# A change to a kernel

A Trainium2 kernel in Tile. Each change is traced through the code before it is run; then its result is given, and at the end why.

## The inputs

From the reference program:

~~~python
D_MODEL = 1024
BATCH = 1
SEQ = 256
DEPTH = 2
MIX_WIDTH = D_MODEL
MLA_HEADS = 8
MLA_V = (MIX_WIDTH // 2) // MLA_HEADS
MLA_NOPE = 64
MLA_ROPE = 32
MLA_Q_LORA = D_MODEL // 4
MLA_KV_LORA = D_MODEL // 8
FOX_HEADS = 8
FOX_HEAD_DIM = (MIX_WIDTH // 2) // FOX_HEADS
FOX_W = FOX_HEADS * FOX_HEAD_DIM
IN_SPLITS = (MLA_Q_LORA, MLA_KV_LORA, MLA_ROPE, FOX_W, FOX_W, FOX_W, FOX_HEADS)
IN_COLS = sum(IN_SPLITS)
Q_BLOCK = 128
ROPE_THETA = 10000.0
D_FF = D_MODEL * 7 // 2
N_EXPERTS = 8
TOP_K = 2
EPS = 1e-6
DEPTH_2 = 1
HEAD_DIM = 64
RWKV_HEADS = 8
RWKV_DIM = RWKV_HEADS * HEAD_DIM
LORA_W = 64
LORA_A = 64
LORA_G = 128
RWKV_COLS = 3 * RWKV_DIM + LORA_W + LORA_A + LORA_G
ATTN_PATTERNS = ((128, 1), (512, 4), (2048, 16))
ATTN_HEADS_PER_GROUP = 4
ATTN_HEADS = ATTN_HEADS_PER_GROUP * len(ATTN_PATTERNS)
ATTN_DIM = ATTN_HEADS * HEAD_DIM
ATTN_COLS = 3 * ATTN_DIM
ATTN_OUT_DIM = ATTN_HEADS_PER_GROUP * HEAD_DIM
ROT_DIM = HEAD_DIM // 4
ROPE_THETA_2 = 500000.0
def setup_inputs(seed=0):
    out = dict(first_inputs(seed))
    for name, value in second_inputs(seed + 1).items():
        if name != "x":
            out[name + "_2"] = value
    return out
def setup_inputs(seed=0):
    import zlib
    import numpy as np
    out = dict(_drawn_inputs(seed))
    spreads = {}
    factors = {'q_norm_g': 3.171,
     'norm1_g_2': 2.999,
     'a_gate0_2': 2.722,
     'gn_w_2': 25.458,
     'gn_b_2': 22.396,
     'q_norm_g_2': 6.99,
     'k_norm_g_2': 8.0,
     'b_merge_2': 6.474,
     'b_router_group_2': 33.715,
     'b_router_expert_2': 38.968,
     'norm2_g_2': 7.449}
    for name, (base, spread) in spreads.items():
        noise = np.random.default_rng([zlib.crc32(name.encode()), seed]).standard_normal(out[name].shape)
        drawn = base * np.exp(spread * noise) if base else spread * noise
        out[name] = jnp.asarray(drawn.astype(out[name].dtype))
    for name, factor in factors.items():
        out[name] = (out[name] * factor).astype(out[name].dtype)
    return out
~~~

## The kernel

This version passes the check below. Parts that the changes do not touch are left out, as marked.

~~~python
import itertools
import math
from contextlib import ExitStack, nullcontext
import numpy as np
import concourse.bass as bass
import concourse.tile as tile
from concourse import mybir
FT = mybir.dt.float32
FR = mybir.dt.float32r
I32 = mybir.dt.int32
AF = mybir.ActivationFunctionType
OP = mybir.AluOpType
AX = mybir.AxisListType
PSUM = bass.MemoryType.PSUM
P = 128
D = 1024
T = 256
NC = D // P
# ... lines 19 to 34 left out
def _consts():
    cols, at, n = [], {}, 0
    def put(name, a):
# ... lines 38 to 41 left out
        at[name] = (n, a.shape[1])
        n += a.shape[1]
        cols.append(a)
# ... lines 45 to 50 left out
def _consts1():
    cols, at, n = [], {}, 0
    def put(name, a):
        nonlocal n
        a = np.asarray(a, np.float32)
        at[name] = (n, a.shape[1])
        n += a.shape[1]
        cols.append(a)
# ... lines 59 to 70 left out
def _consts2():
    cols, at, n = [], {}, 0
    def put(name, a):
        nonlocal n
        a = np.asarray(a, np.float32)
        at[name] = (n, a.shape[1])
        n += a.shape[1]
        cols.append(a)
# ... lines 79 to 84 left out
def _consts4():
    cols, at, n = [], {}, 0
    def put(name, a):
        nonlocal n
        a = np.asarray(a, np.float32)
        at[name] = (n, a.shape[1])
        n += a.shape[1]
        cols.append(a)
# ... lines 93 to 108 left out
    for d in range(2):
        ms = []
        for m in (1, 2, 4, 8, 16):
            same = s32 // (2 * m) == t32 // (2 * m)
            lo, hi = (s32, t32) if d == 0 else (t32, s32)
            ms.append(same & ((lo // m) % 2 == 0) & ((hi // m) % 2 == 1))
# ... lines 115 to 118 left out
def _consts3():
    cols, at, n = [], {}, 0
    def put(name, a):
        nonlocal n
        a = np.asarray(a, np.float32)
        at[name] = (n, a.shape[1])
        n += a.shape[1]
        cols.append(a)
# ... lines 127 to 142 left out
class Ring:
# ... lines 144 to 147 left out
    def add(self, pool, slots, until=None, last=False, width=4096):
        self.sources.insert(len(self.sources) if last else 0, [pool, slots, 0, until, width])
    def plan(self, view, parts):
        self.queue.append((view, parts))
    def pump(self, limit=None):
        while self.issued < len(self.queue) and self.issued != limit:
# ... lines 154 to 162 left out
            self.live.append(view(t))
            self.held.append(src)
# ... lines 165 to 168 left out
    def free(self, n=1, at=0):
        for _ in range(n):
            self.held.pop(at)[2] -= 1
        self.pump()
class Kern:
    def __init__(self, tc, I, out, ctx):
        self.tc, self.nc, self.I, self.out, self.ctx = tc, tc.nc, I, out, ctx
        nc = self.nc
        self.const = ctx.enter_context(tc.tile_pool(name="const", bufs=1))
        self.ringp = ctx.enter_context(tc.tile_pool(name="ring", bufs=NRING))
        self.ring = Ring(nc, nc.sync)
        self.ring.add(self.ringp, NRING, width=4160)
# ... lines 181 to 200 left out
    def vector_rows(self, pool, eng, names, tag="vr"):
        rows = pool.tile([P, P], FT, name="vr", tag=tag, bufs=1)
        r, at = 0, []
        for name in names:
# ... lines 205 to 207 left out
            at.append((name, r, k, a.shape[0] if len(a.shape) > 1 else 1))
            r += k
        return rows, r, at
    def vector_cols(self, psum, rows, r, at, tag="vps"):
# ... lines 212 to 229 left out
    def start(self):
# ... lines 231 to 241 left out
        with tc.tile_pool(name="xld", bufs=2) as xp, tc.tile_pool(name="xps", bufs=2, space=PSUM) as pp:
# ... lines 243 to 255 left out
            self.load_positions(nc.sync, I["positions"], scratch)
            self.rope2 = self.c2.tile([P, 2, T], FT, tag="rope2", name="rope2")
            scratch2 = xp.tile([P, 3, T], FT, tag="rs", name="rs", bufs=2)
            self.load_positions(nc.sync, I["positions_2"], scratch2)
            self.fb = self.b1d.tile([P, 2, 8], FT, name="fb")
            nc.sync.dma_start(out=self.fb, in_=bass.AP(
                tensor=I["fox_forget_b"].tensor, offset=I["fox_forget_b"].offset, ap=[[0, P], [1, 16]]))
            self.ring.pump()
            self.vector_cols(pp, *first)
            self.ada_prep()
            for t in range(NT):
                for c0 in range(0, NC, 4):
                    ps = pp.tile([P, 4, P], FT, name="xps", tag="xps")
                    for c in range(4):
                        nc.tensor.transpose(ps[:, c], xs[t][:, (c0 + c) * P:(c0 + c + 1) * P], self.ident)
                    nc.vector.tensor_copy(self.xT[:, c0:c0 + 4, t * P:(t + 1) * P], ps)
            self.vector_cols(pp, *second)
            self.rope_table(scratch, self.c("invf1"), self.c("sgn1"), self.rope1)
            self.rope_table(scratch2, self.c("invf2"), self.c("sgn2"), self.rope2)
            self.preload(AF.Sqrt, self.rope2[:, 1])
    def stat(self, pool, ps, src, first, last, scale=1.0, tag="sq", bufs=2):
        sq = pool.tile([P, T], FT, tag=tag, name="sq", bufs=bufs)[:, :src.shape[-1]]
        self.nc.scalar.activation(sq, src, AF.Square, scale=scale)
        self.nc.tensor.matmul(ps, self.c("ones"), sq, start=first, stop=last)
    def stat_end(self, r, ps, n, eps):
        self.nc.scalar.activation(r, ps, AF.Sqrt, bias=eps, scale=1.0 / n)
        self.nc.vector.reciprocal(r, r)
    def token_stat(self, pool, sums, c, scale=1.0, tag="sq", bufs=2):
        acc, ps = sums
        sq = pool.tile([P, T], FT, tag=tag, name="sq", bufs=bufs) if c else acc
        self.nc.scalar.activation(sq, self.xT[:, c], AF.Square, scale=scale)
        one = self.c("ones")[:, 0:1]
        if c == NC - 1:
            self.token_sums(ps, acc, one, True, False)
            self.token_sums(ps, sq, one, False, True)
        elif c:
            self.nc.vector.tensor_add(acc, acc, sq)
    def token_sums(self, ps, x, w, first, last):
        for t in range(NT):
            self.nc.tensor.matmul(ps[:, t], x[:, t * P:(t + 1) * P], w, start=first and t == 0, stop=last,
                                  skip_group_check=True)
    def token_rstd(self, r, ps, n, eps):
        self.nc.scalar.activation(r, ps, AF.Sqrt, bias=eps, scale=1.0 / n)
        self.nc.vector.reciprocal(r, r)
    def spread(self, pool, ps, r, tag="ht", bufs=2):
        d = pool.tile([P, T], FT, tag=tag, name="diag", bufs=bufs)
        for t in range(NT):
            dt = d[:, t * P:(t + 1) * P]
            if t:
                self.nc.scalar.activation(dt, self.ident, AF.Copy, scale=r[:, t:t + 1])
            else:
                self.nc.vector.tensor_scalar(dt, self.ident, r[:, t:t + 1], None, op0=OP.mult)
            self.nc.tensor.matmul(ps[:, t * P:(t + 1) * P], self.c("ones"), dt, start=True, stop=True)
        return ps
    def rstd(self, pool, psum, groups, eps):
        G, vec = len(groups), self.nc.vector
        ps = psum.tile([P, G, NT, 1], FT, tag="n", name="rps", bufs=1)
        r = pool.tile([P, G, NT], FT, tag="rstd", name="rstd", bufs=2)
        for i, chunks in enumerate(groups):
            for j, ch in enumerate(chunks):
                sq = pool.tile([P, T], FT, tag="sq", name="sq", bufs=2)
                self.nc.scalar.activation(sq, ch, AF.Square)
                self.token_sums(ps[:, i], sq, self.c("ones")[:, 0:1], i == j == 0, j == len(chunks) - 1)
            self.nc.scalar.activation(r[:, i], ps[:, i, :, 0], AF.Sqrt, bias=eps, scale=1.0 / (P * len(chunks)))
        vec.reciprocal(r, r)
        ps = psum.tile([P, G, T], FT, tag="n", name="rps", bufs=1)
        return [self.spread(pool, ps[:, i], r[:, i]) for i in range(G)]
    def preload(self, func, after=None):
        if after is None:
            self.nc.scalar.activation(self.dummy, self.epst, func)
        else:
            self.nc.scalar.activation(self.dummy, after[:, 0:1], func, bias=self.epst, scale=0.0)
    def rms_mod(self, h, c, g1, shift, r):
        self.nc.vector.scalar_tensor_tensor(h[:, c], self.xT[:, c], g1[:, c:c + 1], r, op0=OP.mult, op1=OP.mult)
        self.nc.scalar.activation(h[:, c], h[:, c], AF.Identity, bias=shift[:, c:c + 1])
    def rms_mod_parts(self, *args):
        for hs in self.rms_mod_iter(*args):
            pass
        return hs
    def rms_mod_iter(self, pool, tmp, psum, g1, shift):
# ... lines 336 to 347 stand in the diff
    def split(self, hi, lo, src):
        self.nc.scalar.activation(hi, src, AF.Copy)
        self.nc.vector.tensor_tensor(lo, src, hi.bitcast(FT), op=OP.subtract)
    def split_w(self, pool, W, n0, m, bufs=4):
        K = W.shape[1]
        parts = [t[:, :K * m].rearrange("p (k m) -> p k m", k=K) for t in self.pair(pool, [P, 1024], "ws", bufs)]
        self.split(*parts, W[:, :, n0:n0 + m])
        return parts
    def product(self, ps, a, b, start, stop, **kw):
        pe = self.nc.tensor
        pe.matmul(ps, a[0], b[0], start=start, stop=False, **kw)
        pe.matmul(ps, a[0], b[1], start=False, stop=False, **kw)
        pe.matmul(ps, a[1], b[0], start=False, stop=stop, **kw)
    def shared(self, ps, i, a, b, start, stop):
        self.product(ps, a, b, start and i == 0, stop, skip_group_check=True)
    def gemm3(self, ps, w, h):
        K = w[0].shape[1]
        for k in range(K):
            self.product(ps, [x[:, k] for x in w], [x[:, k] for x in h], k == 0, k == K - 1)
    def gemm_t(self, ps, W, n0, m, h, ks=None):
        K = W.shape[1]
        for k in range(K):
            self.nc.tensor.matmul(ps, W[:, k, n0:n0 + m], h[:, k], start=(k == 0), stop=(k == K - 1))
    def ada_prep(self):
        nc = self.nc
        self.cpad = self.b1d.tile([P, NC, 32], FT, name="cpad")
        nc.vector.memset(self.cpad, 0.0)
        nc.scalar.activation(self.cpad[:, :, 0], self.vec["c"][0], AF.Silu)
        self.mod = [self.b1c.tile([P, 48], FT, name=f"mod{l}") for l in range(2)]
        self.g1 = [self.b1c.tile([P, 2, NC], FT, name=f"g1_{l}") for l in range(2)]
    def ada_step(self, *args):
        for _ in self.ada_iter(*args):
            pass
    def ada_iter(self, l, j, pool, psum, tag="g", at=0):
        nc = self.nc
# ... lines 383 to 388 stand in the diff
        self.ring.free(at=at)
        row = pool.tile([P, P], FT, tag="arow", name="arow")
        nc.scalar.activation(row, ps[:, :P], AF.Copy)
        yield
        ps2 = psum.tile([P, 512], FT, tag=tag, name="aps2")
        nc.tensor.transpose(ps2[:, :P], row, self.ident)
        self.ada_end(l, j, ps2[:, 0:P:32])
    def ada_sums(self, l, j, W, acc, k0, k1):
        vec = self.nc.vector
        for k in range(k0, k1):
            c = self.cpad[:, k, 0:1]
            if k:
                vec.scalar_tensor_tensor(acc, W[:, k], c, acc, op0=OP.mult, op1=OP.add)
            else:
                vec.tensor_scalar(acc, W[:, k], c, None, op0=OP.mult)
    def ada_sums_end(self, l, j, acc, pool, psum):
        nc = self.nc
        ps = psum.tile([P, 2, P], FT, tag="a", name="aps", bufs=1)
        for g in range(4):
            nc.tensor.matmul(ps[32 * g:32 * g + 32, 0], self.c("ones")[:, :32], acc[:, g * P:(g + 1) * P],
                             start=True, stop=True)
        row = pool.tile([P, P], FT, tag="arow", name="arow")
        nc.scalar.activation(row, ps[:, 0], AF.Copy)
        nc.tensor.transpose(ps[:, 1], row, self.ident)
        self.ada_end(l, j, ps[:, 1, 0:P:32])
    def ada_end(self, l, j, ps):
        nc = self.nc
        nc.vector.tensor_add(self.mod[l][:, 4 * j:4 * j + 4], ps, self.vec["ada_b"][l][:, 4 * j:4 * j + 4])
        for which, (sc, name) in enumerate(((1, "attn_norm_g"), (4, "ffn_norm_g"))):
            if j == 2 * sc + 1:
                nc.vector.scalar_tensor_tensor(self.g1[l][:, which], self.mod[l][:, 8 * sc:8 * sc + 8], 1.0,
                                               self.vec[name][l], op0=OP.add, op1=OP.mult)
    def load_positions(self, eng, positions, s):
        eng.dma_start(out=s[:, 0].bitcast(I32), in_=bass.AP(
            tensor=positions.tensor, offset=positions.offset, ap=[[0, P], [1, T]]))
    def rope_table(self, s, invf, sgn, out):
        nc = self.nc
        pi, ang, k = s[:, 0].bitcast(I32), s[:, 1], s[:, 2]
        nc.vector.tensor_copy(k, pi)
        nc.vector.tensor_scalar(ang, k, invf, None, op0=OP.mult)
        nc.vector.tensor_scalar(k, ang, 1.0 / TWO_PI, None, op0=OP.mult)
        nc.vector.tensor_scalar(k, k, ROUND, None, op0=OP.add)
        nc.vector.tensor_scalar(k, k, -ROUND, None, op0=OP.add)
        nc.vector.scalar_tensor_tensor(ang, k, -PI_A, ang, op0=OP.mult, op1=OP.add)
        nc.vector.scalar_tensor_tensor(ang, k, -PI_B, ang, op0=OP.mult, op1=OP.add)
        nc.vector.tensor_scalar(ang, ang, 3.1415925, -3.1415925, op0=OP.min, op1=OP.max)
        nc.scalar.activation(out[:, 1], ang, AF.Sin)
        nc.scalar.activation(k, ang, AF.Sin, scale=0.5)
        nc.vector.tensor_mul(k, k, k)
        nc.vector.tensor_scalar(out[:, 0], k, -2.0, 1.0, op0=OP.mult, op1=OP.add)
        nc.vector.tensor_scalar(out[:, 1], out[:, 1], sgn, None, op0=OP.mult)
def _spread(n, what):
    m = len(what)
    return {i: what[i * m // n] for i in range(n) if i * m // n != (i + 1) * m // n}
class Block1(Kern):
    ADA0 = 2, 3, 0, 1
    def plan_mixer(self, l, fill, second=lambda: None):
        I = self.I
        w = I["w_in"][l]
        f = lambda t: t[:, :3584].rearrange("p (c n) -> p c n", c=NC)
        self.ring.plan(f, [(lambda t: f(t)[:, :, 0:416], w[:, 0:416].rearrange("(c p) n -> p c n", p=P))])
        second()
        self.ring.plan(
            lambda t: (t[:, :1536].rearrange("p (c n) -> p c n", c=2), t[:, 1536:2560]),
            [(lambda t: t[:, :1536].rearrange("p (c n) -> p c n", c=2),
              I["w_uq"][l].rearrange("(c p) n -> p c n", p=P)),
             (lambda t: t[:, 1536:2560], I["w_ukv"][l])])
        fill(1)
        self.colblocks(w, 416, 928)
        fill(2)
        self.colblocks(w, 928, 1440)
        fill(2)
        self.colblocks(w, 1440, 1960, 520)
        fill(2)
    def out_norm(self, pool, psum, src, g):
        nc = self.nc
        r, = self.rstd(pool, psum, [[src[:, j] for j in range(4)]], self.epst)
        dst = self.pair(pool, [P, 4, T], "on")
        for j in range(4):
            o = pool.tile([P, T], FT, tag="ht", name="on", bufs=2)
            nc.vector.scalar_tensor_tensor(o, src[:, j], g[:, j:j + 1], r, op0=OP.mult, op1=OP.mult)
            self.split(dst[0][:, j], dst[1][:, j], o)
        return dst
    def mixer(self, l, WA, pool, keep, psum, fill):
        nc, ring = self.nc, self.ring
        act, vec, pool_e, pe = nc.scalar, nc.vector, nc.gpsimd, nc.tensor
        mod = self.mod[l]
        def mm(shape, name, tag="sc", bufs=2):
            return psum.tile(shape, FT, tag=tag, name=name, bufs=bufs)
        def g(shape, name):
            return psum.tile(shape, FT, tag="g", name=name)
        if l == 0:
            ps = psum.tile([P, NT, 1], FT, tag="n", name="rps", bufs=1)
            acc = keep.tile([P, T], FT, tag="sqs", name="sqs")
            for c in range(NC):
                self.token_stat(keep, (acc, ps), c)
            self.token_rstd(self.rt[:, 0], ps[:, :, 0], D, self.epst)
        pa, pb = g([P, 2, T], "pa"), g([P, 2, T], "pb")
        w = []
        def pieces(n):
            for _ in range(n):
                k = 2 * len(w)
                if k < 6:
                    w.append(self.split_w(self.wsp, WA[:, k:k + 2], 0, 448, 3))
                else:
                    w.append([pool.tile([P, 2, 512], FR, tag=t, name="ws")[:, :, :448] for t in ("vm", "vf")])
                    self.split(*w[-1], WA[:, k:k + 2, :448])
        def products(k):
            for m, ps in enumerate((pa[:, 0], pa[:, 1], pb[:, 0], pb[:64, 1])):
                self.shared(ps, m % 2, [x[:, k % 2, m * P:min(m * P + P, 448)] for x in w[k // 2]],
# ... lines 499 to 526 stand in the diff
        act.activation(c3[:, 2], pb[:, 0], AF.Copy)
        cos, sin = self.rope1[:, 0], self.rope1[:, 1]
        kr = pool.tile([P, 2, T], FT, tag="rt", name="kr")[:32]
        vec.tensor_mul(kr[:, 0], pb[0:32, 1], cos[0:32])
        vec.tensor_mul(kr[:, 1], pb[32:64, 1], sin[32:64])
        vec.tensor_add(kr[:, 0], kr[:, 0], kr[:, 1])
        k96 = pool.tile([96, 8, T], FT, tag="k96", name="k96")
        pool_e.tensor_copy(k96[64:96], kr[:, 0, None, :].to_broadcast([32, 8, T]))
        WQ, WKV = ring.get()
        wq8 = WQ.rearrange("p c (h n) -> p c h n", h=8)
        wkv8 = WKV.rearrange("p (h n) -> p h n", h=8)
        qw = pool.tile([P, 2, 1024], FT, tag="qw", name="qw")
        kw = pool.tile([P, 512], FT, tag="kw", name="kw")
        v4 = lambda k, o, n: qw[:, k, o:o + 8 * n].rearrange("p (h n) -> p h n", h=8)
        for k in range(2):
            sw = v4(k, 256, 32)
            vec.tensor_copy(v4(k, 0, 32), wq8[:, k, :, 64:96])
            vec.tensor_copy(sw[:, :, 0:16], wq8[:, k, :, 80:96])
            vec.tensor_copy(sw[:, :, 16:32], wq8[:, k, :, 64:80])
            vec.tensor_copy(v4(k, 512, 64), wq8[:, k, :, 0:64])
        vec.tensor_copy(kw.rearrange("p (h n) -> p h n", h=8), wkv8[:, :, 0:64])
        rq, rk = self.rstd(keep, psum, [[c3[:, 0], c3[:, 1]], [c3[:, 2]]], self.epst)
        for j in range(3):
            gn = self.vec["q_norm_g"][l][:, j:j + 1] if j < 2 else self.vec["kv_norm_g"][l]
            vec.scalar_tensor_tensor(c3[:, j], c3[:, j], gn, rq if j < 2 else rk, op0=OP.mult, op1=OP.mult)
        q96 = pool.tile([96, 8, T], FT, tag="q96", name="q96")
        for gr in range(2):
            rt = pool.tile([P, 2, T], FT, tag="rt", name="rt")
            px = mm([P, 2, T], "px")
            for i in range(2):
                for k in range(2):
                    o = 256 * i + P * gr
                    pe.matmul(px[:, i], qw[:, k, o:o + P], c3[:, k], start=(k == 0), stop=(k == 1))
            vec.tensor_mul(rt[:, 0], px[:, 0], cos)
            vec.tensor_mul(rt[:, 1], px[:, 1], sin)
            for j in range(4):
                b = slice(32 * j, 32 * j + 32)
                vec.tensor_add(q96[64:96, 4 * gr + j], rt[b, 0], rt[b, 1])
        for hp in range(4):
            pn = mm([P, 2, T], "pn")
            for k in range(2):
                pe.matmul(pn[:, 0], qw[:, k, 512 + P * hp:512 + P * hp + P], c3[:, k], start=(k == 0), stop=(k == 1))
            pe.matmul(pn[:, 1], kw[:, P * hp:P * hp + P], c3[:, 2], start=True, stop=True)
            for j in range(2):
                act.activation(q96[0:64, 2 * hp + j], pn[64 * j:64 * j + 64, 0], AF.Copy)
                vec.tensor_copy(k96[0:64, 2 * hp + j], pn[64 * j:64 * j + 64, 1])
        vm = pool.tile([P, NT, 512], FT, tag="vm", name="vm")
        for t in range(NT):
            pv = mm([P, 512], "pv")
            pe.matmul(pv, c3[:, 2, t * P:(t + 1) * P], wkv8[:, :, 64:128], start=True, stop=True)
            act.activation(vm[:, t], pv, AF.Copy)
        ring.free()
        fill(1)
        cm = self.c("causal")
        parts = ((0, P, 0, P), (P, 384, P, T))
        def attend(score, V, scale, name, between=lambda: None):
            oT = pool.tile([P, 4, T], FT, tag="oT", name="oT")
            for hp in range(4):
                s = pool.tile([P, 2, 384], FT, tag="s", name="s", bufs=3)
                mx = pool.tile([P, 4, 2, 2], FT, tag="mx", name="mx", bufs=4)
                for j in range(2):
                    ps = mm([P, 512], "sc")
                    for i, (o0, o1, q0, k1) in enumerate(parts):
                        score(ps, 2 * hp + j, o0, o1, q0, k1)
                        vec.tensor_tensor_reduce(s[:, j, o0:o1], ps[:, o0:o1], cm[:, T - k1:], 1.0, NEG,
                                                 op0=OP.add, op1=OP.max, accum_out=mx[:, 0, j, i:i + 1])
                vec.tensor_scalar(mx[:, 1], mx[:, 0], -scale, None, op0=OP.mult)
                for j in range(2):
                    for i, (o0, o1, q0, k1) in enumerate(parts):
                        act.activation(s[:, j, o0:o1], s[:, j, o0:o1], AF.Exp, bias=mx[:, 1, j, i:i + 1], scale=scale,
                                       accum_out=mx[:, 2, j, i:i + 1])
                vec.reciprocal(mx[:, 3], mx[:, 2])
                po = mm([P, 512], "po", "po", 1)
                for j in range(2):
                    hh, b = 2 * hp + j, 64 * j
                    for i, (o0, o1, q0, k1) in enumerate(parts):
                        vec.tensor_scalar(s[:, j, o0:o1], s[:, j, o0:o1], mx[:, 3, j, i:i + 1], None, op0=OP.mult)
                    pt = mm([P, 512], "pt", "pt")
                    for q in range(3):
                        pe.transpose(pt[:, q * P:(q + 1) * P], s[:, j, q * P:(q + 1) * P], self.ident)
# ... lines 607 to 614 left out
            return self.out_norm(keep, psum, oT, self.vec[name][l])
# ... lines 616 to 625 left out
        for dst in (qf, kf):
            W = ring.get()
# ... lines 628 to 634 left out
        W = ring.get()
# ... lines 636 to 642 left out
        pv = [g([P, 512], "fv") for _ in range(NT)]
# ... lines 644 to 658 left out
        act.activation(z[:, 1], z[:, 1], AF.Ln, bias=1.0)
        vec.scalar_tensor_tensor(z[:, 2], z[:, 0], 0.0, z[:, 1], op0=OP.min, op1=OP.subtract)
# ... lines 661 to 664 left out
        f8 = keep.tile([P, T], FT, tag="ht", name="f8", bufs=2)[:8]
# ... lines 666 to 670 left out
        on = attend(fox, vf, 0.125, "fox_out_g", lambda: self.mixer_out(l, on, keep, psum))
        return on
    def mixer_end(self, l, on, pool, psum):
        ps = psum.tile([P, NT, 1], FT, tag="n", name="rps", bufs=1)
        lg = None
        if l:
            vec, sh = self.nc.vector, [P, NC, 8]
            w = pool.tile([P, 2, NC, 8], FT, tag="sq", name="rwg", bufs=2)
            vec.tensor_tensor(w[:, 0], self.rw1, self.g1[l][:, 1, :, None].to_broadcast(sh), op=OP.mult)
# ... lines 680 to 686 left out
        self.mixer_out(l, on, pool, psum, (pool.tile([P, T], FT, tag="sqs", name="sqs"), ps), lg)
# ... lines 688 to 692 left out
    def residual(self, ps, c, g, tok=slice(0, T)):
        x = self.xT[:, c, tok]
        self.nc.vector.scalar_tensor_tensor(x, ps, g[:, c:c + 1], x, op0=OP.mult, op1=OP.add)
    def mixer_out(self, l, on, pool, psum, sums=None, lg=None):
        def stats(c):
            if lg is not None:
                self.token_sums(lg[0], self.xT[:, c], lg[1][:, c], c == 0, c == NC - 1)
            self.token_stat(pool, sums, c)
        W = self.ring.get()
# ... lines 702 to 723 left out
    def ffn(self, l, hs, psum, pool):
        nc, pe = self.nc, self.nc.tensor
        def ada(i):
            if i not in self.ADA:
                yield
                yield
                return
            W = self.ring.get()
            acc = pool.tile([P, 512], FT, tag="acc", name="acc")
            self.ada_sums(*self.ADA[i], W, acc, 0, 4)
            yield
# ... lines 735 to 737 left out
            yield
        hid = self.pair(pool, [P, 28, T], "hid")
        turns = itertools.count()
        def parts(W, n0, m):
            own = next(turns) % 4 == 3
            return self.split_w(pool if own else self.wsp, W, n0, m, 1 if own else 3)
        for n in range(14):
            W = self.ring.get()
            more = ada(n)
            pgs = [psum.tile([P, 2, T], FT, tag="g", name="pg") for _ in range(2)]
# ... lines 748 to 756 left out
            for m in range(2):
# ... lines 758 to 767 left out
                next(more)
# ... lines 769 to 771 left out
        for n in range(7):
            W = self.ring.get()
# ... lines 774 to 779 left out
            for i in range(4):
# ... lines 781 to 791 left out
                if i % 2:
                    next(more)
        self.token_rstd(self.rt[:, 0], sums[1][:, :, 0], D, self.epst)
    def plan_block1(self):
        I = self.I
        def ada(l, j, end=12):
            js = iter(range(j, end))
            def fill(n):
                for _, j in zip(range(n), js):
# ... lines 801 to 806 left out
        for j in self.ADA0[:3]:
# ... lines 808 to 812 left out
        self.plan_mixer(0, ada(0, 4, self.DONE), lambda: ada0(self.ADA0[3]))
# ... lines 814 to 817 left out
    def block1_dense(self, ring1=lambda: None):
        with self.tc.tile_pool(name="b1w", bufs=1) as self.wsp:
            self.dense(ring1)
    def dense(self, ring1):
        tc = self.tc
        def ada(l, j, pool, psum, end=12, tag="g"):
            js = iter(range(j, end))
            def fill(n):
                for _, j in zip(range(n), js):
                    self.ada_step(l, j, pool, psum, tag)
            return fill
        def mix(l):
            with tc.tile_pool(name="b1", bufs=1) as keep, tc.tile_pool(name="ps1", bufs=2, space=PSUM) as psum:
                with tc.tile_pool(name="b1a", bufs=1) as pool:
                    if l == 0:
                        for j in self.ADA0[:3]:
                            self.ada_step(0, j, pool, psum)
                    WA = self.ring.get()
                    on = self.mixer(l, WA, pool, keep, psum, (lambda n: None) if l else ada(0, 4, pool, psum, self.DONE))
                if l:
                    ring1()
                self.mixer_end(l, on, keep, psum)
# ... lines 840 to 842 left out
        with tc.tile_pool(name="b1f", bufs=1) as pool, tc.tile_pool(name="ps1f", bufs=2, space=PSUM) as psum:
            hs = self.rms_mod_parts(pool, pool, psum, self.g1[0][:, 1], self.mod[0][:, 24:32])
            self.ffn(0, hs, psum, pool)
        mix(1)
class Moe(Block1):
# ... lines 848 to 886 left out
    def slots(self, pool, psum, oh, E, between=lambda: None):
# ... lines 888 to 910 left out
    def token_major(self, pool, psum, h):
        nc = self.nc
        ht = pool.tile([P, NT, D], FT, name="htok")
        for c0 in range(0, NC, 4):
            for t in range(NT):
# ... lines 916 to 918 left out
                nc.scalar.copy(ht[:, t, c0 * P:(c0 + 4) * P], ps)
            yield ht
# ... lines 921 to 927 left out
    def moe1(self):
        tc, ring = self.tc, self.ring
        nc, pe, vec, act = self.nc, self.nc.tensor, self.nc.vector, self.nc.scalar
        E, CAP = 8, CAP1
        with ExitStack() as ctx:
            keep = ctx.enter_context(tc.tile_pool(name="m1k", bufs=1))
# ... lines 934 to 942 left out
            parts, todo, slot = [], iter(work), [None]
            def ahead():
                for e, s, n, k in todo:
                    if k == 0:
                        slot[0] = ring.get()
                    parts.append(self.split_w(keep, slot[0][:, k:k + 2], 0, 512, 3) if s < 2 else
                                 self.split_w(keep, slot[0][:, k:k + 1], 0, D, 3))
# ... lines 950 to 952 left out
            with tc.tile_pool(name="m1r", bufs=1) as rp:
                r = self.spread(rp, psum.tile([P, 512], FT, tag="gu", name="rps")[:, :T], self.rt[:, 0])
                h = rp.tile([P, NC, T], FT, tag="h", name="h")
                chunks = iter(range(NC))
                def between():
                    for c in chunks:
                        self.rms_mod(h, c, self.g1[1][:, 1], self.mod[1][:, 24:32], r)
                        return
                oh, m = self.top2(keep, self.lg1, E, between)
                for _ in chunks:
                    assert False
                TM = self.token_major(keep, psum, h)
                next(TM)
                sel, pos = self.slots(keep, psum, oh, E, ahead)
                ht = next(TM)
# ... lines 968 to 974 left out
            def gather(e, c0):
# ... lines 976 to 978 left out
                for c in range(4):
                    for t in range(NT):
                        pe.matmul(ps[:, c], ht[:, t, (c0 + c) * P:(c0 + c + 1) * P], GT[0][:, t],
                                  start=(t == 0), stop=(t == NT - 1))
                self.split(xs[0][:, c0:c0 + 4], xs[1][:, c0:c0 + 4], ps)
            def scatter_table(e):
# ... lines 985 to 993 left out
                late.append((2, transposes))
# ... lines 995 to 1005 left out
            G = self.gates(keep, oh, m, E)
            over = self.most(keep, psum, sel, E)
            for e, s, n, k in work:
                if s < 2 and k == 0:
                    if s == 0:
                        gu = []
                    gu.append(psum.tile([P, 512], FT, tag="gu", name="gu"))
                if s == 2 and n == k == 0:
                    acc = [psum.tile([P, 512], FT, tag="acc", name="acc", bufs=2) for _ in range(2)]
# ... lines 1015 to 1027 left out
                if s == 1 and k == 6:
# ... lines 1029 to 1038 left out
                    late.append((1, transposes))
# ... lines 1040 to 1072 left out
            self.overflow(over, E, CAP, 28, ht, pos, sel, G, self.I["moe_w_gate"][0], self.I["moe_w_up"][0],
                          self.I["moe_w_down"][0], add, again)
    def overflow(self, over, E, cap, nf, ht, pos, sel, G, wg, wu, wd, add, end=None, scale=None):
# ... lines 1076 to 1079 left out
        with tc.If(most > cap):
            with tc.tile_pool(name="ov", bufs=1) as pool, tc.tile_pool(name="ovp", bufs=4, space=PSUM) as psum, \
                    tc.tile_pool(name="ovd", bufs=1, space=bass.MemoryType.DRAM) as dpool:
# ... lines 1083 to 1087 left out
                with tc.For_i(0, E) as e:
# ... lines 1089 to 1092 left out
                    for r in range(passes):
# ... lines 1094 to 1103 left out
                        for c in range(NC):
                            ps = psum.tile([P, 512], FT, tag="f", name="fx")
                            for t in range(NT):
                                pe.matmul(ps[:, :P], ht[:, t, c * P:(c + 1) * P], oh[:, t],
# ... lines 1108 to 1116 left out
                        xs.append(x)
                        gs.append(g)
                        ys.append(y)
                    with tc.For_i(0, nf) as f:
# ... lines 1121 to 1127 left out
                        for r in range(passes):
                            ps = [psum.tile([P, 512], FT, tag="f", name="fh") for _ in range(2)]
# ... lines 1130 to 1144 left out
        return psum.tile([P, NT, 2], FT, tag=tag, name="nps", bufs=bufs)
    def norm_stats(self, pool, sums, c0, **kw):
        for c in range(c0, c0 + 2):
            sq = pool.tile([P, T], FT, name="sq", **kw)
            self.nc.scalar.activation(sq, self.xT[:, c], AF.Square)
            self.token_sums(sums, sq, self.gg[:, c], c == 0, c == NC - 1)
    def norms(self, sums):
# ... lines 1152 to 1157 left out
        act.activation(r, a, AF.Sqrt, bias=self.epst, scale=1.0 / D)
        vec.reciprocal(self.rt, self.rt)
class Block2(Moe):
# ... lines 1161 to 1166 left out
        r, at = 0, {}
# ... lines 1168 to 1183 left out
        cols, rows, r, at = self.vec2
# ... lines 1185 to 1236 left out
    def hsum(self, psum, src, n, name, tag):
        out = []
        for j in range(0, n, 2):
# ... lines 1240 to 1242 left out
            out.append(ps)
# ... lines 1244 to 1249 left out
    def hspread(self, psum, rows, n, name, tag):
        out = []
        for j in range(0, n, 2):
# ... lines 1253 to 1256 left out
            out.append(ps)
        return out
    def rwkv(self, hs, pool, tmp, pg, psum, late):
# ... lines 1260 to 1262 left out
        def tl(shape, tag, bufs=1):
# ... lines 1264 to 1266 left out
        def shifted(W, m, dst, ci):
            ps = pg.tile([P, 512], FT, tag="g", name="sh")
            self.gemm3(ps[:, :T], self.split_w(tmp, W, m * P, P, 2), hs)
# ... lines 1270 to 1274 left out
        W = ring.get()
        xx = tmp.tile([P, 2, T], FT, tag="xx", name="xx")
# ... lines 1277 to 1279 left out
        w0, w1 = (tl([P, 4096], "w", 2) for _ in range(2))
# ... lines 1281 to 1285 left out
        for i, dst in enumerate((r, k, v)):
            W = ring.get()
# ... lines 1288 to 1291 left out
        xw = tmp.tile([64, T], FT, tag="xw", name="xw")
# ... lines 1293 to 1299 left out
        for d in range(2):
            for m in range(4):
                ps = psum.tile([P, 512], FT, tag="n", name="ag")
                pe.matmul(ps[:, :T], UP[64:128, d, m * P:(m + 1) * P], xx[64:128, 0], start=True, stop=True)
                act.activation(a[:, d, m], ps[:, :T], AF.Sigmoid, bias=V["a_gate0_2"][:, 4 * d + m:4 * d + m + 1])
# ... lines 1305 to 1313 left out
        t1 = tmp.tile([P, 4, T], FT, tag="t1", name="t1")
# ... lines 1315 to 1338 left out
        yield
        pool, psum, early, after = late
# ... lines 1341 to 1350 left out
        def te(shape, tag, bufs=1):
            return early.tile(shape, FT, tag=tag, name=tag, bufs=bufs)
        def prep(d, ch, n):
# ... lines 1354 to 1360 left out
            E = te([P, 3, 4, 64], "E")
# ... lines 1362 to 1507 left out
        for n in range(8):
            if n + AHEAD < 8:
                ahead.append(prep(*jobs[n + AHEAD], n + AHEAD))
# ... lines 1511 to 1519 left out
        act.activation(rn, self.hrows(psum, t1, 4, "va", "c"), AF.Sqrt, bias=self.gneps[0:32], scale=1.0 / 64)
# ... lines 1521 to 1528 left out
    def dilated(self, hs, pool, pg, psum):
# ... lines 1530 to 1534 left out
        def tl(shape, tag, bufs=1):
            return pool.tile(shape, FT, tag=tag, name=tag, bufs=bufs)
        qk = []
        for which, gname in (("q", "q_norm_g_2"), ("k", "k_norm_g_2")):
            x = tl([P, 6, T], "aq" + which)
            sq = tl([P, 6, T], "asq")
            for b in range(2):
                W = ring.get()
                first = which == "q" and b == 0
                if first:
                    pq = [pg.tile([P, 2, T], FT, tag="g", name="qp") for _ in range(2)]
# ... lines 1546 to 1561 left out
            act.activation(rn, self.hrows(psum, sq, 6, "an", "n"), AF.Sqrt, bias=self.epst[0:32], scale=1.0 / 64)
# ... lines 1563 to 1573 left out
            qk.append(x)
            yield
        q, k = qk
        v = tl([P, NT, 768], "av")
        for b in range(2):
            W = ring.get()
            pv = [pg.tile([P, 512], FT, tag="g", name="vp") for _ in range(NT)]
# ... lines 1581 to 1589 left out
        yield
# ... lines 1591 to 1593 left out
        for i in (0, 2, 1, 3):
# ... lines 1595 to 1598 left out
                ps = psum.tile([P, NT, T], FT, tag="at", bufs=4, name="as")
# ... lines 1600 to 1611 left out
            for t in range(NT):
                act.activation(s[:, t], s[:, t], AF.Exp, bias=st[:, 0, i, t:t + 1], scale=0.125,
# ... lines 1614 to 1616 left out
            for g in range(3):
                ps = psum.tile([P, 2, T], FT, tag="at", bufs=4, name="apt")
# ... lines 1619 to 1621 left out
                pT.append(tl([P, 2, T], "apT", 3))
                (act.copy if g % 2 else vec.tensor_copy)(pT[g], ps)
            po = psum.tile([P, NT, 64], FT, tag="at", bufs=4, name="apo")
# ... lines 1625 to 1633 left out
            yield
        ps = psum.tile([P, 2, T], FT, tag="at", bufs=4, name="aot")
# ... lines 1636 to 1639 left out
    def merge_gates(self, psum, sg, b0, b1, product):
        nc, ring = self.nc, self.ring
        for b in range(b0, b1):
            W = ring.get()
            for m in range(4):
# ... lines 1645 to 1647 left out
                nc.scalar.activation(sg[:, c], ps, AF.Tanh, bias=self.bm[:, c:c + 1], scale=0.5)
            ring.free()
    def merge(self, psum, pool, rw, sg, psum2):
        nc, vec, ring = self.nc, self.nc.vector, self.ring
        where = itertools.cycle("vk")
        def parts(W, k0, n0, m):
            w = rw.tile([P, 2, 4, m], FR, tag=next(where), name="ws")
# ... lines 1655 to 1663 left out
        ring.free(at=2)
        hi = pool.tile([P, NC, T], FR, tag="h", name="mg")
        for c in range(0, NC, 2):
# ... lines 1667 to 1672 left out
            nc.scalar.activation(hi[:, c:c + 2], m, AF.Copy, scale=0.5)
        ring.free(at=2)
        lo = [x.tile([P, 4, T], FR, tag=t, name="mg1") for x, t in ((rw, "g"), (pool, "yr"))]
        for c in range(0, NC, 2):
            vec.scalar_tensor_tensor(lo[c // 4][:, c % 4:c % 4 + 2], sg[:, c:c + 2], 0.5, hi[:, c:c + 2].bitcast(FT),
                                     op0=OP.mult, op1=OP.subtract)
        r = self.spread(pool, psum2.tile([P, 512], FT, name="r1")[:, :T], self.rt[:, 0], "ya", 1)
        for c in range(NC):
            vec.scalar_tensor_tensor(self.xT[:, c], self.xT[:, c], self.fg[:, 0, c:c + 1], r, op0=OP.mult, op1=OP.mult)
        self.preload(AF.Sqrt, hi[:, NC - 1].bitcast(FT))
        sums = pool.tile([P, T], FT, tag="c2", name="sqs"), psum2.tile([P, NT, 1], FT, name="rps")
        lg = psum2.tile([P, NT, 36], FT, name="pl")
        def stats(c):
            self.token_sums(lg, self.xT[:, c], self.rw2[:, c], c == 0, c == NC - 1)
            self.token_stat(pool, sums, c, tag="ya", bufs=1)
        for n, W in enumerate(WO):
            for m in range(4):
                c = 4 * n + m
                ps = psum.tile([P, 512], FT, tag="g", name="w2")
                for k in range(NC):
                    if k % 4 == 0:
                        w = parts(W, k, m * P, P)
                    self.product(ps[:, :T], (w[:, 0, k % 4], w[:, 1, k % 4]), (hi[:, k], lo[k // 4][:, k % 4]),
                                 k == 0, k == NC - 1)
                vec.tensor_add(self.xT[:, c], self.xT[:, c], ps[:, :T])
# ... lines 1698 to 1705 left out
    def block2_mix(self, right, left):
        tc = self.tc
        rw = self.rw = left.enter_context(tc.tile_pool(name="rw", bufs=1))
        with ExitStack() as ctx:
# ... lines 1710 to 1715 left out
            B = ctx.enter_context(ExitStack())
# ... lines 1717 to 1719 left out
            with ExitStack() as A:
                pa = A.enter_context(tc.tile_pool(name="b2pa", bufs=2, space=PSUM))
                da = A.enter_context(tc.tile_pool(name="da", bufs=1))
                h = self.b2.tile([P, NC, T], FT, tag="h", name="h")
                hs = self.pair(da, [P, NC, T], "hs")
                with tc.manual_schedule():
                    r = self.spread(da, pg.tile([P, 512], FT, tag="g", name="rps")[:, :T], self.rt[:, 1], "diag", 1)
                    for c in range(NC + 1):
                        if c < NC:
                            self.nc.vector.scalar_tensor_tensor(h[:, c], self.xT[:, c], self.fg[:, 1, c:c + 1],
# ... lines 1730 to 1734 left out
                for _ in self.dilated(hs, da, pg, pa):
                    pass
                R = self.rwkv(hs, rw, da, pg, pa, late)
                next(R)
                self.merge_gates(pg, sg, 0, GATES, lambda ps, W, n: self.gemm3(
                    ps, self.split_w(da, W, n, P, 2), hs))
            late.append(B.enter_context(tc.tile_pool(name="rwj", bufs=1)))
            late.append(B.enter_context(tc.tile_pool(name="b2pd", bufs=2, space=PSUM)))
            E = B.enter_context(ExitStack())
            late.append(E.enter_context(tc.tile_pool(name="rwe", bufs=1)))
            self.ringz = right.enter_context(ExitStack())
            def slots(n):
                self.ring.add(self.ringz.enter_context(tc.tile_pool(name="ringz", bufs=n, side="right")), n)
# ... lines 1748 to 1752 left out
            late.append(after)
# ... lines 1754 to 1757 left out
            for _ in R:
                pass
# ... lines 1760 to 1786 left out
    def moe2(self):
        tc, ring = self.tc, self.ring
        nc, pe, vec, act = self.nc, self.nc.tensor, self.nc.vector, self.nc.scalar
        E, CAP, NQ = 32, CAP2, 8
        with ExitStack() as ctx:
            keep = ctx.enter_context(tc.tile_pool(name="m2k", bufs=1))
# ... lines 1793 to 1795 left out
            self.xtok = self.xT.rearrange("p c t -> p (c t)").rearrange("p (t d) -> p t d", t=NT)
            ht = keep.tile([P, NT, D], FT, name="htok")
            rows = []
            for t in range(NT):
                for c0 in range(0, NC, 4):
                    ps = psum.tile([P, 512], FT, tag="acc" if t else "gu2", name="htp", bufs=2)
                    for c in range(4):
                        pe.transpose(ps[:, c * P:(c + 1) * P], self.xT[:, c0 + c, t * P:(t + 1) * P], self.ident)
                    act.activation(ht[:, t, c0 * P:(c0 + 4) * P], ps, AF.Copy, scale=self.rt[:, 0, t:t + 1])
                    rows.append((self.xtok[:, t, c0 * P:(c0 + 4) * P], ps))
# ... lines 1806 to 1810 left out
            m = keep.tile([P, NT], FT, name="gm")
            w = keep.tile([P, NT, 4], FT, name="gw4")
            og = keep.tile([P, NT, 4], FT, name="og")
            ix = keep.tile([P, NT], FT, name="gi")
# ... lines 1815 to 1821 left out
            le = keep.tile([P, NT, 4, 8], FT, name="le")
            vec.tensor_tensor(le, lg[:, :, 4:36].rearrange("p t (g e) -> p t g e", g=4),
                              og[:, :, :, None].to_broadcast([P, NT, 4, 8]), op=OP.add)
            oh, mm = self.top2(keep, le.rearrange("p t g e -> p t (g e)"), E)
            sel, pos = self.slots(keep, psum, oh, E)
# ... lines 1827 to 1838 left out
            def gather(x, GT, c0, n=4):
                ps = psum.tile([P, n, P], FT, tag="gu", name="xps")
                for c in range(n):
                    for t in range(NT):
                        pe.matmul(ps[:, c], ht[:, t, (c0 + c) * P:(c0 + c + 1) * P], GT[:, t],
# ... lines 1844 to 1873 left out
            for q in range(NQ):
                ps = [psum.tile([P, 512], FT, tag="gu2", name="gu2", bufs=2) for _ in range(2)]
                for s in range(2):
                    for k in range(0, NC, 2):
                        if q == s == 0 and k < 6:
                            gather(x, GT, k + 2, 2)
                        W = ring.get()
# ... lines 1881 to 1885 left out
                    if s == 0 and q == 0:
                        vec.tensor_tensor(w, lg4, m[:, :, None].to_broadcast([P, NT, 4]), op=OP.subtract)
                        act.activation(w, w, AF.Exp)
                        gp = keep.tile([P, NT], FT, name="gp")
                        vec.tensor_reduce(gp, w, axis=AX.X, op=OP.add)
                        vec.reciprocal(gp, gp)
                        G = self.gates(keep, oh, mm, E, scale=gp)
                        over = self.most(keep, psum, sel, E)
# ... lines 1894 to 1909 left out
                acc = [psum.tile([P, 512], FT, tag="acc", name="acc", bufs=2) for _ in range(2)]
# ... lines 1911 to 1915 left out
                if q + 1 < NQ:
                    for f in range(4):
                        W = ring.get()
# ... lines 1919 to 1928 left out
                else:
                    for o in range(2):
                        for f in range(0, 4, 2):
                            W = ring.get()
# ... lines 1933 to 1947 left out
            self.overflow(over, E, CAP, 4, ht, pos, sel, G, self.I["w_gate_2"][0], self.I["w_up_2"][0],
                          self.I["w_down_2"][0], add, lambda *_: [write(o) for o in range(2)], scale=g2)
def program(tc, I, out):
    with ExitStack() as ctx:
        K = Block2(tc, I, out, ctx)
        K.plan_block1()
        n0 = len(K.ring.queue)
        K.plan_moe1()
        n1 = len(K.ring.queue)
        K.plan_b2()
        K.plan_b2b()
        K.plan_b2c()
        K.plan_moe2()
        K.xT = K.const.tile([P, NC, T], FT, name="xT")
        with ExitStack() as C2:
            K.c2 = C2.enter_context(tc.tile_pool(name="c2", bufs=1, side="right"))
            with tc.tile_pool(name="b1c", bufs=1) as K.b1c:
                with ExitStack() as X:
                    K.ring.add(X.enter_context(tc.tile_pool(name="ringx", bufs=2, side="right")), 2, n1, True, 4160)
                    def ring1():
                        K.ring.add(X.enter_context(tc.tile_pool(name="ringy", bufs=3, side="right")), 3, n1)
                        K.ring.pump()
                    with tc.tile_pool(name="b1d", bufs=1) as K.b1d:
                        K.start()
                        K.block1_dense(ring1)
                    with tc.manual_schedule():
                        K.moe1()
            K.ring.sources = [s for s in K.ring.sources if s[3] is None]
            with ExitStack() as L2:
                K.block2_mix(C2, L2)
                with tc.manual_schedule():
                    K.moe2()
# ... lines 1980 to 1987 left out
def kernel(**inputs):
# ... lines 1989 to 2001 left out
    for i, (shape, dtype) in enumerate(_OUTS):
        dt = _mybir.dt.from_np(_np.dtype(dtype))
        outs.append(nc.dram_tensor(f"out_{i}_dram", shape, dt, kind="ExternalOutput").ap())
# ... lines 2005 to 2008 left out
~~~

## The check

Each version is built for the chip and then run in the instruction-level simulator with its race detector on. The run must end, and the outputs must be finite and agree with the reference within bounds. A version can fail by a data race, a semaphore race, a deadlock, NaN or inf, wrong values, a read of memory that it has not written, or a refusal by the build. The simulator fills memory that was never written with NaN and refuses most reads of bytes that still belong to an earlier tile. Tile gives a tile its slot at its first write; tiles of one tag take their slots in the order in which the code first writes them, while other ready work may be reordered; a deadlock over slots is found when the kernel is built.

## Change 1, to the kernel above

~~~diff
--- before.py
+++ after.py
@@ -336,12 +336,16 @@
         nc = self.nc
         r = self.spread(tmp, psum.tile([P, 512], FT, tag="n", name="rps", bufs=1)[:, :T], self.rt[:, 0])
         hi, lo = self.pair(pool, [P, NC, T], "hs")
-        for c in range(NC):
-            t = tmp.tile([P, T], FT, tag="ht", name="ht", bufs=2)
-            nc.vector.scalar_tensor_tensor(t, self.xT[:, c], g1[:, c:c + 1], r, op0=OP.mult, op1=OP.mult)
-            nc.scalar.activation(hi[:, c], t, AF.Identity, bias=shift[:, c:c + 1])
-            nc.vector.scalar_tensor_tensor(lo[:, c], t, shift[:, c:c + 1], hi[:, c].bitcast(FT),
-                                           op0=OP.add, op1=OP.subtract)
+        ts = []
+        for c in range(NC + 1):
+            if c < NC:
+                ts.append(tmp.tile([P, T], FT, tag="ht", name="ht", bufs=2))
+                nc.vector.scalar_tensor_tensor(ts[c], self.xT[:, c], g1[:, c:c + 1], r, op0=OP.mult, op1=OP.mult)
+                nc.scalar.activation(hi[:, c], ts[c], AF.Identity, bias=shift[:, c:c + 1])
+            if c:
+                b = c - 1
+                nc.vector.scalar_tensor_tensor(lo[:, b], ts[b], shift[:, b:c], hi[:, b].bitcast(FT),
+                                               op0=OP.add, op1=OP.subtract)
             yield hi, lo
     def pair(self, pool, shape, tag, bufs=1):
         return [pool.tile(shape, FR, tag=tag + x, name=tag + x, bufs=bufs) for x in "hl"]
@@ -383,6 +387,8 @@
         W = self.ring.get()
         ps = psum.tile([P, 512], FT, tag=tag, name="aps")
         for k in range(NC):
+            if k == NC // 2:
+                yield
             for g in range(4):
                 nc.tensor.matmul(ps[32 * g:32 * g + 32, :P], self.cpad[:, k], W[:, k, g * P:(g + 1) * P],
                                  start=(k == 0), stop=(k == NC - 1))
@@ -499,28 +505,31 @@
                             [x[:, k] for x in hs], k == 0, k == NC - 1)
         with self.tc.manual_schedule() if l == 0 else nullcontext():
             H = self.rms_mod_iter(pool, keep, psum, self.g1[l][:, 0], mod[:, 0:8])
-            for _ in range(4):
+            A = self.ada_iter(0, self.ADA0[3], keep, psum, "sc", at=1) if l == 0 else iter(())
+            K = iter(range(NC))
+            def some(n, f, it):
+                for _, k in zip(range(n), it):
+                    f(k)
+            for _ in range(5):
                 hs = next(H)
             vec.tensor_copy(WA[:, :, 416:432], WA[:, :, 400:416])
             vec.tensor_copy(WA[:, :, 432:448], WA[:, :, 384:400])
-            pieces(2)
-            if l == 0:
-                A = self.ada_iter(0, self.ADA0[3], keep, psum, "sc", at=1)
-                next(A)
-            for k in range(1):
-                products(k)
-            for _ in A if l == 0 else ():
+            next(A, None)
+            pieces(1)
+            some(2, products, K)
+            next(A, None)
+            pieces(1)
+            some(1, products, K)
+            for _ in A:
                 pass
-            for _ in range(2):
-                next(H)
+            next(H)
+            next(H)
             pieces(1)
-            for k in range(1, 4):
-                products(k)
-            for _ in range(2):
-                next(H)
+            some(1, products, K)
+            for _ in H:
+                pass
             pieces(1)
-            for k in range(4, NC):
-                products(k)
+            some(NC, products, K)
         ring.free()
         c3 = pool.tile([P, 3, T], FT, tag="c3", name="c3")
         act.activation(c3[:, 0:2], pa, AF.Copy)
~~~

### Trace

1. Hunks in order.
 - `rms_mod_iter`: the loop runs NC + 1 = 9 trips. The tiles of tag "ht" (bufs=2) are kept in `ts`, and `lo[:, b]` with b = c - 1 is written one trip late. Touches `hs` hi/lo, "ht" and `shift`.
 - `ada_iter`: a new `yield` at k == 4, in the middle of the matmuls into one `aps` bank.
 - `mixer`: five `next(H)` instead of four before the WA copies. `A` is made up front, and is `iter(())` for l = 1. `pieces` and `products` interleave differently through `some` and the iterator `K`. A's remaining parts come after products 0 to 2. PSUM tags are "sc" (aps), "g" (pa, pb) and "n" (the spread); the ring free is at=1.

2. "ht" slots. The spread's `diag` takes slot 0 of "ht", ts[0] slot 1, ts[1] slot 0, ts[2] slot 1. Is ts[2] written while ts[0] still has a reader to come? Trip 1 writes ts[1], then `lo[:, 0]` reads ts[0]; trip 2 then writes ts[2]. The last reader of ts[c-1] is emitted in trip c and the slot is reused in trip c+1. ts[1] replaces `diag`, whose readers are the spread matmuls, all emitted earlier. Even in a manual order no instruction waits on a later one. Trip 8 only writes lo[7] from ts[7]. Two slots suffice.

3. Indices of the late lo. For b = c - 1, `shift[:, b:c]` is one column, b. At c = 1 that is 0:1, at c = 5 it is 4:5, at c = 8 it is 7:8. Shape [P, 1] is right for the scalar operand. All operands are in SBUF and start at partition 0, so the two-input quadrant warning does not apply.

4. `rms_mod_parts`, the FFN caller, exhausts the generator and returns the last hs. All nine trips run, so lo[7] is written before `ffn`.

5. `ada_iter` split. `ada_step` drains the generator, so the extra yield is silent there. In `mixer`, the first `next(A, None)` does `ring.get()`, the aps tile and k = 0..3. The second does k = 4..7, `ring.free(at=1)` and the row copy. The `for` does the transpose and `ada_end`. Between the halves, products(0) and products(1) write `pa` and `pb`, tag "g". Can their start flags clear the aps bits? The Trainium skill's PSUM page says that `first_mm` clears one 2 KiB bank in the quadrants written; aps is [P, 512] fp32, a whole bank of its own. No other "sc" tile is taken between the halves. The sum survives.

6. Products and pieces, l = 0. pieces gives w[0]; `some(2)` draws k = 0, 1, both w[0]. zip pulls `range` first, so no k is lost when it ends. pieces gives w[1]; k = 2 uses w[1]. pieces gives w[2]; k = 3 uses w[1]. pieces gives w[3] (tags "vm", "vf"); k = 4..7 use w[2] and w[3]. All eight run once and in order: start at k = 0, stop at k = 7. The "ws" tag has three slots per half, for w[0] to w[2], so nothing must be reused.

7. hs before products. Five nexts give hi[0..4] and lo[0..3], which covers k = 0..3. Two more give hi[5], hi[6], lo[4], lo[5]. `for _ in H` gives hi[7], lo[6], lo[7] before k = 4..7. For l = 1 the same holds with A empty, and `next(A, None)` is legal there.

8. Ring. WA is held first and the ada weights second, so at=1 still names the ada slot. Its last readers, k = 4..7, are emitted before the free. The free's DMA waits for PE work that needs only cpad and W. No cycle is seen.

9. Who writes `shift`? The call passes `mod[:, 0:8]`, and `ada_end` writes `self.mod[l][:, 4 * j:4 * j + 4]`. With `ADA0 = 2, 3, 0, 1`, `dense` runs ADA0[:3] before the mixer: j = 2 writes 8:12, j = 3 writes 12:16 (then g1), j = 0 writes 0:4. Columns 4:8 come only from ADA0[3] = 1, which is A.

10. Is column 4 read before A ends? Trips 0 to 3 read bias columns 0 to 3. The fifth `next(H)` is trip c = 4, which emits `nc.scalar.activation(hi[:, c], ts[c], AF.Identity, bias=shift[:, c:c + 1])`, a read of mod[0][:, 4:5]. It stands before the first `next(A, None)`, while the `tensor_add` into mod[0][:, 4:8] stands in the part drained after products(2). In the old code only four nexts preceded A's completion, so column 4 was written first.

11. Could something else cover it? `ada_prep` only allocates mod0 and memsets only cpad. `fill` for l = 0 starts at j = 4, columns 16 and up. Dependencies follow trace order, so this read gets no wait on the later write; the write would instead wait on the read. Inside the manual schedule ACT also has it first: the row copy of A sits behind this activation on that FIFO. So the read precedes the write on every run, all 128 partitions, in bytes never written.

12. Consequence. Those bytes hold the NaN fill. If nothing stopped at the read, hi[:, 4] would be NaN; lo[:, 4] at c = 5 would use the correct shift after A but subtract NaN, and products(4) would spread it over pa and pb. For l = 1, the fills of layer 1 by `ADA` in `ffn` precede its mixer; part of those lines is left out, but the l = 0 fault comes earlier.

13. Weighing. Slots, PSUM groups, product order and ring all close. The one certain fault is the bias read of mod[0] column 4 ahead of its only writer. It is met in the first mixer, before any output. The forecast is a read of never-written memory, with NaN as its visible form if the check names it by value.

Verdict before the run: it reads memory that it has not written, or goes out of bounds (chance of passing: 3 in 100).

### Result

The version read memory that it had not written, or went out of bounds.

~~~text
RuntimeError: Attempt to read data for sbuf tensor mod0_132 (id: 30) accessed memory that's uninitialized
~~~

## Trying a fix

Steps 9 to 12 found it: `mod0_132` is `mod[0]`, and the fifth `next(H)` reads its column 4 as bias before `ada_end` for j = 1 writes 4:8. Trip c = 4 must therefore follow the drain of `A`.

~~~diff
--- before.py
+++ after.py
@@ -511,5 +511,5 @@
                 for _, k in zip(range(n), it):
                     f(k)
-            for _ in range(5):
+            for _ in range(4):
                 hs = next(H)
             vec.tensor_copy(WA[:, :, 416:432], WA[:, :, 400:416])
@@ -523,4 +523,5 @@
             for _ in A:
                 pass
+            next(H)
             next(H)
             next(H)
~~~

Four trips read only bias columns 0 to 3 and give lo[0..2], enough for products 0 to 2. Three trips after `A` give hi[4..6] and lo[3..5], so product 3 has lo[3] and the rest still comes before k = 4. ts[3] keeps its slot until trip 4 reads it, and ts[5] takes it only in trip 5. The remaining risk is a second fault behind this one, in the split `aps` group or in left-out lines. Chance of passing: 91 in 100.

The patched version passed the check.

The patched version passed, which bears out that the bias read of trip c = 4 has to stand after the drain of `A`. It cures the fault and was not run on a chip. It gives up one part of the change, the fifth trip ahead of `A`: chunk 4's normalization and `lo[:, 3]` now come after the drain. The late `lo`, the `yield` at `NC // 2` and the iterator `K` stay, none of them tested alone.

## Why change 1 failed

The deciding rule comes from the tool: Tile orders conflicting accesses by program order, so a read placed before its only writer gets no wait. Before the change, only trips c = 0 to 3 ran ahead of the end of `A`, and they read columns that `ADA0[:3]` had filled. A chip could be harmed, since ACT would add whatever those bytes held as bias to `hi[:, 4]` (not run). The late `lo[:, 4]` uses the right shift and subtracts that `hi`, so it offsets a small finite error in part, but not a NaN or a large value, and `product` never multiplies the low half of the weights by `lo`.

The trace in hindsight. The right cause was reached. Steps 9 to 11 decided it: step 9 mapped each `j` to its four columns, step 10 placed the fifth `next(H)` before `A`, and step 11 ruled out another writer. The result settles the doubt left in step 12: the checker stopped at the read itself, before any NaN was reported. That the failing version was built and reached the simulator shows no deadlock over the slots of step 2 or the ring of step 8; the PSUM bits and `K` are not tested by the failing run; the patched version passes with the late `lo`, the `yield` at `NC // 2` and the iterator `K`, with four trips before `A` and five after it. Step 12 leaned on left-out `ffn` lines for l = 1, without bearing on the finding.

To carry over. When a generator that reads a column per trip is advanced further ahead of another generator that writes those columns, map each trip to its column and each writer step to the columns it fills, and compare the two at the new counts of `next`.
